# A change to a kernel

A Trainium2 kernel in Tile for eight cores. Each change is traced through the code before it is run; then its result is given, and at the end why.

## The inputs

From the reference program:

~~~python
D_MODEL = 2048
BATCH = 1
SEQ = 256
DEPTH = 2
CHUNK = 64
N_MIXERS = 2
N_HGRN_LAYERS = (DEPTH + 1) // 2
N_GMLP_LAYERS = DEPTH // 2
HGRN_EXPAND = 128
HGRN_HEADS = D_MODEL // HGRN_EXPAND
FORGET_DIM = HGRN_HEADS * HGRN_EXPAND
HGRN_HEAD_V = D_MODEL // HGRN_HEADS
HGRN_IN_WIDTH = 2 * FORGET_DIM + 2 * D_MODEL
GMLP_BLOCK = 128
GMLP_HALF = D_MODEL
GMLP_GROUPS = 16
GMLP_GROUP_DIM = GMLP_HALF // GMLP_GROUPS
D_FF = 4 * D_MODEL
NORM_EPS = 1e-6
kernel_name = "hgrn2_gmlp_interleaved_trunk"
_drawn_inputs = setup_float32
def setup_float32(seed: int = 0) -> dict:
    key = jax.random.key(0)
    ks = jax.random.split(key, 16)
    f32 = jnp.float32
    nrm = lambda k, shape, scale: jax.random.normal(k, shape, f32) * scale
    return {
        "x": nrm(ks[0], (BATCH, SEQ, D_MODEL), 1.0),
        "norm_mix": 1.0 + nrm(ks[1], (DEPTH, D_MODEL), 0.05),
        "norm_mlp": 1.0 + nrm(ks[2], (DEPTH, D_MODEL), 0.05),
        "final_norm": 1.0 + nrm(ks[3], (D_MODEL,), 0.05),
        "hgrn_w_in": nrm(ks[4], (N_HGRN_LAYERS, D_MODEL, HGRN_IN_WIDTH), D_MODEL ** -0.5),
        "hgrn_w_out": nrm(ks[5], (N_HGRN_LAYERS, D_MODEL, D_MODEL), D_MODEL ** -0.5),
        "hgrn_g_norm": 1.0 + nrm(ks[6], (N_HGRN_LAYERS, HGRN_HEAD_V), 0.05),
        "hgrn_lb_logits": nrm(ks[7], (DEPTH + 1, FORGET_DIM), 0.5),
        "gmlp_w_in": nrm(ks[8], (N_GMLP_LAYERS, D_MODEL, 2 * GMLP_HALF), D_MODEL ** -0.5),
        "gmlp_w_out": nrm(ks[9], (N_GMLP_LAYERS, GMLP_HALF, D_MODEL), GMLP_HALF ** -0.5),
        "gmlp_ln_gain": 1.0 + nrm(ks[10], (N_GMLP_LAYERS, GMLP_HALF), 0.05),
        "gmlp_ln_bias": nrm(ks[11], (N_GMLP_LAYERS, GMLP_HALF), 0.02),
        "gmlp_w_spatial": nrm(ks[12], (N_GMLP_LAYERS, GMLP_GROUPS, GMLP_BLOCK, GMLP_BLOCK), GMLP_BLOCK ** -0.5),
        "gmlp_b_spatial": 1.0 + nrm(ks[13], (N_GMLP_LAYERS, GMLP_GROUPS, GMLP_BLOCK), 0.1),
        "mlp_w1": nrm(ks[14], (DEPTH, D_MODEL, D_FF), D_MODEL ** -0.5),
        "mlp_w2": nrm(ks[15], (DEPTH, D_FF, D_MODEL), D_FF ** -0.5),
    }
def setup_float32(seed=0):
    import zlib
    import numpy as np
    out = dict(_drawn_inputs(seed))
    spreads = {}
    factors = {'gmlp_ln_gain': 3.694, 'gmlp_ln_bias': 8.0}
    for name, (base, spread) in spreads.items():
        noise = np.random.default_rng([zlib.crc32(name.encode()), seed]).standard_normal(out[name].shape)
        drawn = base * np.exp(spread * noise) if base else spread * noise
        out[name] = __import__('jax').numpy.asarray(drawn.astype(out[name].dtype))
    for name, factor in factors.items():
        out[name] = (out[name] * factor).astype(out[name].dtype)
    return out
def setup_inputs():
    return {k: jnp.asarray(v).astype(jnp.bfloat16) for k, v in setup_float32(0).items()}
~~~

## The kernel

This version passes the check below. Parts that the changes do not touch are left out, as marked.

~~~python
from concourse import mybir, masks
import concourse.bass as bass
import heapq
ACT = mybir.ActivationFunctionType
OP = mybir.AluOpType
F32 = mybir.dt.float32
BF16 = mybir.dt.bfloat16
I32 = mybir.dt.int32
AX = mybir.AxisListType
EPS = 1e-6
C8 = ("core_a", "core_b", "hbm")
def input_shard_spec():
    return {
        "norm_mlp": (None, C8),
        "final_norm": (C8,),
        "hgrn_w_out": (None, None, C8),
        "hgrn_lb_logits": (None, C8),
        "gmlp_w_out": (None, None, C8),
        "gmlp_ln_gain": (None, C8),
        "gmlp_ln_bias": (None, C8),
        "gmlp_w_spatial": (None, C8, None, None),
        "gmlp_b_spatial": (None, C8, None),
# ... lines 23 to 25 left out
def kernel(tc, ins, outs):
# ... lines 27 to 29 left out
    V, S, P, T = nc.vector, nc.scalar, nc.gpsimd, nc.tensor
    DEP = mybir.DependencyInfo(mybir.DependencyClass.Sync, mybir.DependencyReason.DATA)
# ... lines 32 to 34 left out
    def pump(n=1, gate=None):
        for _ in range(min(n, len(pend))):
            _, out_ap, in_ap, small = pend.pop(0)
            d = nc.sync.dma_start(out=out_ap, in_=in_ap)
            if small:
                continue
            if len(wq) >= st["pace"]:
                tc.add_manual_dep(d.ins, wq[-st["pace"]].ins.name, DEP, reason="pace")
            if gate is not None:
                tc.add_manual_dep(d.ins, gate.ins.name, DEP, reason="gate")
                gate = None
            wq.append(d)
    def need(key):
        while any(e[0] == key for e in pend):
            pump()
    def wdma(out_ap, in_ap, key=None, small=False):
        pend.append((key, out_ap, in_ap, small))
# ... lines 52 to 57 left out
    ):
        def mm():
            return pp.tile([128, 512], F32, name="mm", tag="mm", bufs=5)
        def sm():
            return pp.tile([128, 512], F32, name="sm", tag="sm", bufs=3)
        def smb():
            return pp.tile([128, 1024], BF16, name="smb", tag="sm", bufs=3)
        S.preload_act_table_set("natural_log_exp_and_others")
        rmx = ap.tile([18, 128], BF16, name="rmx")
        S.dma_start(out=rmx[0:16, :], in_=ins["norm_mix"][0, :].rearrange("(k p) -> k p", p=128))
        xf_t = wp.tile([128, 16384], BF16, name="xf", tag="W", bufs=3)
        xf = xf_t[:, 0:4096].rearrange("p (c h f) -> p c h f", c=2, h=2)
        for hf in range(2):
# ... lines 71 to 73 left out
        rows = ap.tile([32, 128], BF16, name="rows")
        R_MLP, R_LB, R_GN, R_LNG = 0, 4, 10, 11
        S.dma_start(out=rows[4:10, :], in_=ins["hgrn_lb_logits"][:, :].rearrange("l (m p) -> (l m) p", p=128))
        S.dma_start(out=rows[0:4, :], in_=ins["norm_mlp"][:, :].rearrange("l (m p) -> (l m) p", p=128))
        S.dma_start(out=rows[10:11, :], in_=ins["hgrn_g_norm"][:, :])
        S.dma_start(out=rows[11:13, :], in_=ins["gmlp_ln_gain"][:, :].rearrange("l (m p) -> (l m) p", p=128))
        w_in = wp.tile([128, 4, 16, 256], BF16, name="w_in", tag="W", bufs=3)
        def load_wo(src, name, ks=range(0, 16, 4), t=None):
            if t is None:
                t = wp.tile([128, 16, 256], BF16, name=name, tag="WO", bufs=2)
            for k in ks:
                wdma(t[:, k:k + 4, :], src[0, 128 * k:128 * (k + 4), :].rearrange("(k p) f -> p k f", p=128), name)
            return t
        def load_w1(l):
            t = wp.tile([128, 16, 1024], BF16, name=f"w1_{l}", tag="W", bufs=3)
            for c in range(0, 1024, 256):
                for k in range(0, 16, 4):
                    wdma(t[:, k:k + 4, c:c + 256],
                         ins["mlp_w1"][l, 128 * k:128 * (k + 4), c:c + 256].rearrange("(k p) f -> p k f", p=128), ("w1", l, c // 256))
            return t
        def load_w2(l):
            t = wp.tile([128, 8, 2048], BF16, name=f"w2_{l}", tag="W", bufs=3)
            for c in range(0, 2048, 256):
                for k in range(0, 8, 4):
                    wdma(t[:, k:k + 4, c:c + 256],
                         ins["mlp_w2"][l, 128 * k:128 * (k + 4), c:c + 256].rearrange("(k p) f -> p k f", p=128), ("w2", l, c // 256))
            return t
        xo = ap.tile([128, 2, 256], BF16, name="xo")
        for qi, qo in enumerate((1, 0, 2, 3)):
            if qi == 2:
                wdma(rmx[16:18, :], ins["norm_mix"][1, bass.ds(pid * 256, 256)].rearrange("(k p) -> k p", p=128), small=True)
                for hf in range(2):
                    wdma(xo[:, hf, :], ins["x"][0, 128 * hf:128 * hf + 128, bass.ds(pid * 256, 256)], small=True)
            for k in range(0, 16, 4):
                wdma(w_in[:, qi, k:k + 4, :],
                     ins["hgrn_w_in"][0, 128 * k:128 * (k + 4), bass.ds(pid * 256 + 2048 * qo, 256)].rearrange("(k p) f -> p k f", p=128))
        pump(99)
        w_out = load_wo(ins["hgrn_w_out"], "w_out")
        wsp = ap.tile([128, 2, 128], BF16, name="wsp")
        wdma(wsp[:], ins["gmlp_w_spatial"][0, :, :, :].rearrange("g t s -> t g s"), small=True)
        brow = ap.tile([1, 2, 128], BF16, name="brow")
        wdma(brow[:], ins["gmlp_b_spatial"][0:1, :, :], small=True)
        lnb = ap.tile([128, 256], BF16, name="lnb")
        wdma(lnb[:], ins["gmlp_ln_bias"][0:1, :].broadcast_to([128, 256]), small=True)
        grow = ap.tile([128, 256], BF16, name="grow")
        wdma(grow[:], ins["final_norm"][:].rearrange("(o f) -> o f", o=1).broadcast_to([128, 256]), small=True)
        w1 = [load_w1(0), None]
        w2 = [load_w2(0), None]
        pump(999)
        identb = ap.tile([128, 128], BF16, name="identb")
        masks.make_identity(nc, identb[:])
        hp_cm = tc.sbuf_pool(name="hg", bufs=1)
        onesb = ap.tile([128, 512], BF16, name="onesb")
        V.memset(onesb[:], 1.0)
        onesf = ap.tile([128, 128], F32, name="onesf")
        V.memset(onesf[:], 1.0)
        epst = ap.tile([128, 1], F32, name="epst")
        V.memset(epst[:], EPS)
        mhalf = ap.tile([128, 1], F32, name="mhalf")
        V.memset(mhalf[:], -0.5)
        mone = ap.tile([128, 1], F32, name="mone")
        V.memset(mone[:], -1.0)
        identf = ap.tile([128, 128], F32, name="identf")
        V.tensor_copy(out=identf[:], in_=identb[:])
        def halves(t):
            return [t[:, 2048 * hf:2048 * hf + 2048].rearrange("p (r f) -> p r f", r=8) for hf in range(2)]
        xs_t = [ap.tile([128, 4096], BF16, name=f"xs{i}") for i in range(3)]
        xs = [halves(t) for t in xs_t]
        xT = xs_t[1][:].rearrange("p (k t) -> p k t", k=16)
        xsm = [ap.tile([128, 8, 2], F32, name=f"xsm{i}") for i in range(11)]
        shared = [t[:] for t in xs_t] + [t[:] for t in xsm]
        with tc.collective(replica_groups=[list(range(8))], shared_outs=shared, sems=40) as cc:
            def ag(dst, src, **how):
                s = cc.sems[st["sem"]]
                st["sem"] += 1
                inc = cc.remote_dma_broadcast_einops(dst, src, remote_sem=s, **(how or {"repeat": "R p f -> S p R f"}))
                cc.wait_inc(s, inc, acquire=[dst])
            def a2a(dst, src):
                ag(dst, src, rearrange="R p S f -> S p R f")
            def small_send(src, n):
                t = xsm[st["sm"]]
                st["sm"] += 1
                ag(t[:, :, 0:n], src)
                return t[:, :, 0:n]
            def small_recv(t, n):
                r = ap.tile([128, n], F32, name="smr", tag="smr", bufs=8)
                V.tensor_reduce(out=r[:], in_=t.rearrange("p r n -> p n r"), axis=AX.X, op=OP.add)
                return r
            def bc_row(col, dst, eng=None):
                dg = ap.tile([128, 128], F32, name="dg", tag="dg", bufs=2)
                V.tensor_scalar(out=dg[:], in0=identf[:], scalar1=col, scalar2=None, op0=OP.mult)
                p_ = sm()
                T.matmul(p_[:, 0:128], lhsT=onesf[:], rhs=dg[:], start=True, stop=True)
                if eng is S:
                    S.activation(out=dst, in_=p_[:, 0:128], func=ACT.Copy)
                else:
                    V.tensor_copy(out=dst, in_=p_[:, 0:128])
            hp = hp_cm.__enter__()
            Et = [hp.tile([128, 2, 8, 128], BF16, name=f"Et{hf}") for hf in range(2)]
            for hf in range(2):
                V.memset(Et[hf][:], 0.0)
            os_ = [ap.tile([128, 256], BF16, name=f"os{hf}") for hf in range(2)]
            sct = [hp.tile([128, 2, 128], BF16, name=f"sct{hf}") for hf in range(2)]
            for hf in range(2):
                P.memset(sct[hf][:], 0.0)
            cmask = ap.tile([128, 2, 128], F32, name="cmask")
# ... lines 180 to 182 left out
            def warm_up(n):
                warm = warm0 if not st["w"] else sm()
                for _ in range(n):
                    T.matmul(warm[:, 0:512], lhsT=onesb[:, 0:128], rhs=onesb[:], start=True, stop=True)
            warm0 = mm()
            warm_up(4)
            prx = smb()
            T.transpose(prx[:, 0:16], rmx[0:16, :], identb[0:16, 0:16])
            pmx = ap.tile([128, 16], F32, name="pmx")
            V.tensor_copy(out=pmx[:], in_=prx[:, 0:16])
            pmx1 = ap.tile([128, 2], F32, name="pmx1")
            def g_mix(l, m):
                return pmx1[:, m:m + 1]
            ssp = ap.tile([128, 2, 2], F32, name="ssp")
            par = ap.tile([128, 13], F32, name="par")
            pr = sm()
            rc0 = ap.tile([128, 2], F32, name="rc0")
            rsb0 = ap.tile([128, 256], F32, name="rsb0")
            lbm = ap.tile([128, 2], F32, name="lbm")
            lbe = ap.tile([128, 3, 2], F32, name="lbe")
            lbs = ap.tile([128, 2], F32, name="lbs")
            lb = ap.tile([128, 2], F32, name="lb")
            oml = ap.tile([128, 2], F32, name="oml")
            SL = [slice(0, 128), slice(128, 256)]
            def rc_chain(hf):
                P.tensor_tensor(out=rc0[:, hf:hf + 1], in0=ssp[:, hf, 0:1], in1=ssp[:, hf, 1:2], op=OP.add)
                S.activation(out=rc0[:, hf:hf + 1], in_=rc0[:, hf:hf + 1], func=ACT.Ln, bias=epst[:], scale=1.0 / 2048)
                S.activation(out=rc0[:, hf:hf + 1], in_=rc0[:, hf:hf + 1], func=ACT.Exp, scale=-0.5)
            def rc_diag(hf):
                dg = ap.tile([128, 128], F32, name="dg", tag="dg", bufs=2)
                V.tensor_scalar(out=dg[:], in0=identf[:], scalar1=rc0[:, hf:hf + 1], scalar2=None, op0=OP.mult)
                return dg
            def rc_row(hf, dg):
                p_ = sm()
                T.matmul(p_[:, 0:128], lhsT=onesf[:], rhs=dg[:], start=True, stop=True)
                S.activation(out=rsb0[:, SL[hf]], in_=p_[:, 0:128], func=ACT.Copy)
            def params():
                lg = [par[:, R_LB + 2 * j:R_LB + 2 * j + 2] for j in range(3)]
                V.tensor_tensor(out=lbm[:], in0=lg[0], in1=lg[1], op=OP.max)
                V.tensor_tensor(out=lbm[:], in0=lbm[:], in1=lg[2], op=OP.max)
                for j in range(3):
                    P.tensor_tensor(out=lbe[:, j, :], in0=lg[j], in1=lbm[:], op=OP.subtract)
                S.activation(out=lbe[:], in_=lbe[:], func=ACT.Exp)
                P.tensor_tensor(out=lbs[:], in0=lbe[:, 0, :], in1=lbe[:, 1, :], op=OP.add)
                P.tensor_tensor(out=lbs[:], in0=lbs[:], in1=lbe[:, 2, :], op=OP.add)
                P.tensor_tensor(out=lbs[:], in0=lbs[:], in1=mone[:].to_broadcast([128, 2]), op=OP.pow)
                P.tensor_tensor(out=lb[:], in0=lbe[:, 0, :], in1=lbs[:], op=OP.mult)
                P.tensor_scalar(out=oml[:], in0=lb[:], scalar1=-1.0, scalar2=1.0, op0=OP.mult, op1=OP.add)
            def turn(n, ch, hf):
                px = smb() if n < 2 else pp.tile([128, 1024], BF16, name="mmb", tag="mm", bufs=5)
                for k in range(8):
                    T.transpose(px[:, 128 * k:128 * k + 128], xf[:, ch, hf, 128 * k:128 * k + 128], identb[:])
                warm_up(1)
                gx = pmx[:, 8 * ch:8 * ch + 8].unsqueeze(2).to_broadcast([128, 8, 128])
                V.tensor_tensor(out=xT[:, 8 * ch:8 * ch + 8, SL[hf]], in0=px[:].rearrange("p (k t) -> p k t", k=8), in1=gx, op=OP.mult)
                junk = ap.tile([128, 1024], BF16, name="junk", tag="junk", bufs=1)
                S.activation(out=junk[:], in_=xf[:, ch, hf, :], func=ACT.Square, accum_out=ssp[:, hf, ch:ch + 1])
# ... lines 240 to 243 left out
            dgs[0] = rc_diag(0)
            T.matmul(pr[:, 0:13], lhsT=rows[0:13, :], rhs=identb[0:13, 0:13], start=True, stop=True)
            S.activation(out=par[:], in_=pr[:, 0:13], func=ACT.Copy)
            turn(2, 0, 1)
            h0 = ap.tile([128, 2, 256], F32, name="h0", tag="h", bufs=3)
            h0g = ap.tile([128, 2, 256], F32, name="h0g", tag="hgp", bufs=1)
            def g_mlp(l, m):
                return par[:, R_MLP + 2 * l + m:R_MLP + 2 * l + m + 1]
            def own_columns():
                px = smb()
                for m in range(2):
                    for hf in range(2):
                        T.transpose(px[:, 256 * m + 128 * hf:256 * m + 128 * hf + 128], xo[:, hf, 128 * m:128 * m + 128], identb[:])
                S.activation(out=h0[:].rearrange("p m t -> p (m t)"), in_=px[:, 0:512], func=ACT.Copy)
                pr = sm()
                T.matmul(pr[:, 0:2], lhsT=rmx[0:18, :], rhs=identb[0:18, 16:18], start=True, stop=True)
                S.activation(out=pmx1[:], in_=pr[:, 0:2], func=ACT.Copy)
            def own_gain():
                for m in range(2):
                    P.tensor_scalar(out=h0g[:, m, :], in0=h0[:, m, :], scalar1=g_mlp(0, m), scalar2=None, op0=OP.mult)
            def ht(name, dt=F32):
                return hp.tile([128, 2, 256], dt, name=name, tag=name, bufs=1)
            def proj(ps, q_, kts, hf, heads):
                for kt in kts:
                    for h in heads:
                        o = ps[h][:, 0:128] if len(ps) == 2 else ps[0][:, 128 * h:128 * h + 128]
                        mmul(o, lhsT=w_in[:, q_, kt, 128 * h:128 * h + 128], rhs=xT[:, kt, SL[hf]], start=(kt == 0), stop=(kt == 15))
            def evac(dst, ps, hf):
                sl = SL[hf]
                if len(ps) == 2:
                    for h in range(2):
                        V.tensor_tensor(out=dst[:, h, sl], in0=ps[h][:, 0:128], in1=rsb0[:, sl], op=OP.mult)
                else:
                    V.tensor_tensor(out=dst[:, :, sl], in0=ps[0][:, 0:256].rearrange("p (h t) -> p h t", h=2),
                                    in1=rsb0[:, sl].unsqueeze(1).to_broadcast([128, 2, 128]), op=OP.mult)
            def mmi(ps, kts, hf):
                for kt in kts:
                    mmul(ps[:, 0:256], lhsT=xT[:, kt, SL[hf]], rhs=w_in[:, 2, kt, :], start=(kt == 0), stop=(kt == 15))
# ... lines 282 to 289 left out
            vt = hp.tile([128, 2, 256], BF16, name="vt")
            kd = hp.tile([128, 2, 128], BF16, name="kd")
            kdt = hp.tile([128, 2, 128], BF16, name="kdt")
            SA = hp.tile([128, 2, 128], BF16, name="SA")
            qi_ = hp.tile([128, 2, 128], BF16, name="qi_")
            def f_evac(hf):
                sl = SL[hf]
                evac(fs, pf[hf], hf)
                V.tensor_scalar(out=fs[:, :, sl], in0=fs[:, :, sl], scalar1=-9.9, scalar2=None, op0=OP.max)
            def f_logs(hf):
                sl = SL[hf]
                S.activation(out=e1[:, :, sl], in_=fs[:, :, sl], func=ACT.Exp, scale=-1.0)
                S.activation(out=L1[:, :, sl], in_=e1[:, :, sl], func=ACT.Ln, bias=1.0)
                P.tensor_tensor(out=u[:, :, sl], in0=fs[:, :, sl], in1=L1[:, :, sl], op=OP.add)
            def f_logs2(hf):
                for h in range(2):
                    S.activation(out=M1[:, h, SL[hf]], in_=e1[:, h, SL[hf]], func=ACT.Ln, bias=1.0, scale=lb[:, h:h + 1])
            def scans(hf):
                for h in range(2):
                    V.tensor_tensor_scan(out=b[:, h, SL[hf]], data0=M1[:, h, SL[hf]], data1=L1[:, h, SL[hf]], initial=0.0, op0=OP.add, op1=OP.subtract)
                (P if hf else V).tensor_tensor(out=bp[:, :, SL[hf]], in0=b[:, :, SL[hf]], in1=u[:, :, SL[hf]], op=OP.add)
            def decay(hf, i2):
                t0 = 128 * hf
                n = 32 * (i2 + 1)
                D = hp.tile([128, 2, 2, 128], F32, name="D", tag="D", bufs=2)
                r = b[:, :, t0 + 32 * i2 + 7:t0 + 32 * i2 + 24:16].unsqueeze(3).to_broadcast([128, 2, 2, n])
                q_ = bp[:, :, t0:t0 + n].unsqueeze(2).to_broadcast([128, 2, 2, n])
                V.tensor_tensor(out=D[:, :, :, 0:n], in0=r, in1=q_, op=OP.subtract)
                return lambda: S.activation(out=Et[hf][:, :, 2 * i2:2 * i2 + 2, 0:n], in_=D[:, :, :, 0:n], func=ACT.Exp)
            def q_evac(hf):
                sl = SL[hf]
                evac(qs, pq[hf], hf)
                V.tensor_scalar(out=qc[:, :, sl], in0=qs[:, :, sl], scalar1=-40.0, scalar2=None, op0=OP.max)
            def q_logs(hf):
                sl = SL[hf]
                S.activation(out=qc[:, :, sl], in_=qc[:, :, sl], func=ACT.Exp, scale=-1.0)
                S.activation(out=Lq[:, :, sl], in_=qc[:, :, sl], func=ACT.Ln, bias=1.0)
            def q_arg1(hf):
                sl = SL[hf]
                V.tensor_tensor(out=A1[:, :, sl], in0=b[:, :, sl], in1=Lq[:, :, sl], op=OP.subtract)
            def q_arg2(hf):
                sl = SL[hf]
                V.tensor_tensor(out=A2[:, :, sl].rearrange("p h (i j) -> p h i j", j=16), in0=A1[:, :, sl].rearrange("p h (i j) -> p h i j", j=16),
                                in1=b[:, :, 128 * hf + 7:128 * hf + 128:16].unsqueeze(3).to_broadcast([128, 2, 8, 16]), op=OP.subtract)
            def q_exp(hf):
                S.activation(out=A2[:, :, SL[hf]], in_=A2[:, :, SL[hf]], func=ACT.Exp)
            def q_tilde(hf):
                sl = SL[hf]
                for h in range(2):
                    V.scalar_tensor_tensor(out=qt[:, h, sl], in0=qs[:, h, sl], scalar=oml[:, h:h + 1], in1=A2[:, h, sl], op0=OP.mult, op1=OP.mult)
            def g_evac(hf):
                sl = SL[hf]
                evac(gs, pg[hf], hf)
                V.tensor_scalar(out=gc[:, :, sl], in0=gs[:, :, sl], scalar1=-40.0, scalar2=None, op0=OP.max)
            def g_logs(hf):
                sl = SL[hf]
                S.activation(out=gc[:, :, sl], in_=gc[:, :, sl], func=ACT.Exp, scale=-1.0)
                S.activation(out=Lg[:, :, sl], in_=gc[:, :, sl], func=ACT.Ln, bias=1.0)
            def scores(hf):
                psc = sm()
                for h in range(2):
                    for i in range(8):
                        T.matmul(psc[:, 128 * h + 16 * i:128 * h + 16 * i + 16], lhsT=Et[hf][:, h, i, :],
                                 rhs=qt[:, h, 128 * hf + 16 * i:128 * hf + 16 * i + 16], start=True, stop=True)
                V.copy_predicated(out=sct[hf][:].rearrange("p h t -> p (h t)"), mask=cmask[:].rearrange("p h t -> p (h t)").bitcast(I32), data=psc[:, 0:256])
            def vout(hf, pv):
                S.activation(out=vt[:, hf, :], in_=pv[:, 0:256], func=ACT.Copy, scale=rc0[:, hf:hf + 1])
            def attend(hf):
                po = sm()
                for h in range(2):
                    T.matmul(po[:, 128 * h:128 * h + 128], lhsT=vt[:, hf, 128 * h:128 * h + 128], rhs=sct[hf][:, h, :], start=True, stop=(hf == 0))
                    if hf == 1:
                        T.matmul(po[:, 128 * h:128 * h + 128], lhsT=SA[:, h, :], rhs=qi_[:, h, :], start=False, stop=True)
                sq = hp.tile([128, 256], BF16, name="sq", tag="sq", bufs=2)
                S.activation(out=sq[:], in_=po[:, 0:256], func=ACT.Square)
                return po, sq
            def norm_log(sq):
                pb = sm()
                T.matmul(pb[:, 0:256], lhsT=onesb[:, 0:128], rhs=sq[:], start=True, stop=True)
                Lo = hp.tile([128, 2, 128], F32, name="Lo", tag="Lo", bufs=1)
                S.activation(out=Lo[:].rearrange("p h t -> p (h t)"), in_=pb[:, 0:256], func=ACT.Ln, bias=epst[:], scale=1.0 / 128)
                return Lo
            def gated(hf, po):
                t1 = hp.tile([128, 2, 128], F32, name="t1", tag="t1", bufs=1)
                V.scalar_tensor_tensor(out=t1[:], in0=po[:, 0:256].rearrange("p (h t) -> p h t", h=2), scalar=par[:, R_GN:R_GN + 1], in1=gs[:, :, SL[hf]], op0=OP.mult, op1=OP.mult)
                return t1
            def norm_exp(hf, Lo):
                V.scalar_tensor_tensor(out=Lo[:], in0=Lo[:], scalar=0.5, in1=Lg[:, :, SL[hf]], op0=OP.mult, op1=OP.add)
                S.activation(out=Lo[:], in_=Lo[:], func=ACT.Exp, scale=-1.0)
            def o_out(hf, t1, Lo):
                V.tensor_tensor(out=os_[hf][:].rearrange("p (h t) -> p h t", h=2), in0=t1[:], in1=Lo[:], op=OP.mult)
                ag(xs[0][hf], os_[hf][:])
            clk = {"t": 0.0, "n": 0}
            heap = []
            class Task:
                def __init__(self, gen, at):
                    self.gen, self.done, self.val = gen, False, None
                    heapq.heappush(heap, (at, clk["n"], self))
                    clk["n"] += 1
            def run_due():
                while heap and heap[0][0] <= clk["t"]:
                    at, _, t = heapq.heappop(heap)
                    try:
                        d = next(t.gen)
                        heapq.heappush(heap, (at + d, clk["n"], t))
                        clk["n"] += 1
                    except StopIteration as e:
                        t.done, t.val = True, e.value
            def spend(us):
                clk["t"] += us
                run_due()
            def spawn(gen, delay=0.0):
                return Task(gen, clk["t"] + delay)
            def join(t):
                while not t.done:
                    clk["t"] = max(clk["t"], heap[0][0])
                    run_due()
                return t.val
            def kslice(t, kt):
                return t[:, kt // 2, 128 * (kt % 2):128 * (kt % 2) + 128]
            def sumsq(h, sl):
                sqt = ap.tile([128, 2, 128], BF16, name="sqt", tag="sqt", bufs=2)
                S.activation(out=sqt[:], in_=h[:, :, sl], func=ACT.Square)
                yield 1.2
                p_ = sm()
                for m in range(2):
                    T.matmul(p_[:, 0:1], lhsT=sqt[:, m, :], rhs=onesb[:, 0:1], start=(m == 0), stop=(m == 1))
                c = ap.tile([128, 1], F32, name="ssc", tag="ssc", bufs=8)
                V.tensor_copy(out=c[:], in_=p_[:, 0:1])
                return small_send(c[:], 1)
            def ms_eps(ss):
                r = ap.tile([128, 1], F32, name="mse", tag="mse", bufs=8)
                V.tensor_scalar(out=r[:], in0=ss, scalar1=1.0 / 2048, scalar2=EPS, op0=OP.mult, op1=OP.add)
                return r
            def rsqrt_col(ss):
                r = ms_eps(ss)
                q = ap.tile([128, 1], F32, name="rsq", tag="rsq", bufs=8)
                P.tensor_tensor(out=q[:], in0=r[:], in1=mhalf[:], op=OP.pow)
                return q
            def out_proj_pe(W, src):
                need("w_out" if W is w_out else "wgo")
                pw = [mm(), mm()]
                for m in range(2):
                    out_proj_part(W, src, pw, m)
                    spend(1.05)
                return pw
            def out_proj_part(W, src, pw, m):
                for kt in range(16):
                    mmul(pw[m][:, 0:128], lhsT=W[:, kt, 128 * m:128 * m + 128], rhs=kslice(src, kt), start=(kt == 0), stop=(kt == 15))
            def out_proj_post(pw, hold, holdg, gain, hf, hnew, dst, after):
                sl = SL[hf]
                hg = ap.tile([128, 256], BF16, name="hg", tag="hg", bufs=4)
# ... lines 442 to 444 left out
                for m in range(2):
                    V.tensor_tensor(out=hnew[:, m, sl], in0=pw[m][:, 0:128], in1=hold[:, m, sl], op=OP.add)
                yield 2.0
                t = yield from sumsq(hnew, sl)
                yield 6.0
                r = ms_eps(small_recv(t, 1)[:])
                V.reciprocal(out=r[:], in_=r[:])
                yield 1.2
                return (yield from after(r, hf))
            def s2_row(r, hf):
                s2 = ap.tile([128, 128], F32, name="s2", tag="s2", bufs=2)
                dg = ap.tile([128, 128], F32, name="dg", tag="dg", bufs=2)
                V.tensor_scalar(out=dg[:], in0=identf[:], scalar1=r[:], scalar2=None, op0=OP.mult)
                for m in range(2):
                    P.tensor_scalar(out=h1g[:, m, SL[hf]], in0=h1[:, m, SL[hf]], scalar1=g_mix(1, m), scalar2=None, op0=OP.mult)
                yield 1.5
                p_ = sm()
                T.matmul(p_[:, 0:128], lhsT=onesf[:], rhs=dg[:], start=True, stop=True)
                S.activation(out=s2[:], in_=p_[:, 0:128], func=ACT.Copy)
                return s2
            def mlp_up(W, src):
                aT = ap2.tile([128, 8, 128], BF16, name="aT", tag="aT", bufs=2)
                def evac(f, n, p_):
                    r = ap2.tile([128, 256], F32, name="rl", tag="rl", bufs=2)
                    S.activation(out=r[:, 0:128 * n], in_=p_[:, 0:128 * n], func=ACT.Relu)
                    V.tensor_tensor(out=aT[:, f:f + n, :].rearrange("p a t -> p (a t)"), in0=r[:, 0:128 * n], in1=r[:, 0:128 * n], op=OP.mult)
                def quarter(c):
                    need(("w1", 0 if W is w1[0] else 1, c))
                    for f in (2 * c, 2 * c + 1):
                        if f % 2 == 0 or f == 7:
                            p_ = mm()
                        o = 128 * (f % 2) if f < 6 else 0
                        for kt in range(16):
                            mmul(p_[:, o:o + 128], lhsT=W[:, kt, 128 * f:128 * f + 128], rhs=kslice(src, kt), start=(kt == 0), stop=(kt == 15))
                        if f >= 6:
                            evac(f, 1, p_)
                        elif f % 2 == 1:
                            evac(f - 1, 2, p_)
                        spend(1.05)
                return aT, quarter
            def mlp_up_all(W, src):
                aT, q = mlp_up(W, src)
                for c in range(4):
                    q(c)
                return aT
            def mlp_down(aT, pt, part):
                W = w2[0]
                for c in range(8):
                    need(("w2", 0, c))
                ptf = pt[:].rearrange("p s f -> p (s f)")
                groups = [((0,), (1,))] + [((2, 3),)] + [(tuple(range(c, c + 4)),) for c in (4, 8)] + [((12, 13),), ((14, 15),)]
                for gi in part:
                    banks = [(cts, mm()) for cts in groups[gi]]
                    n = 0
                    if len(banks) == 2:
                        for k in range(8):
                            for cts, p_ in banks:
                                mmul(p_[:, 0:128], lhsT=W[:, k, 128 * cts[0]:128 * cts[0] + 128], rhs=aT[:, k, :], start=(k == 0), stop=(k == 7))
                        spend(1.05)
                    else:
                        cts, p_ = banks[0]
                        for j, ct in enumerate(cts):
                            for k in range(8):
                                mmul(p_[:, 128 * j:128 * j + 128], lhsT=W[:, k, 128 * ct:128 * ct + 128], rhs=aT[:, k, :], start=(k == 0), stop=(k == 7))
                            if j % 2 == 1:
                                spend(1.05)
                    for bi, (cts, p_) in enumerate(banks):
                        w = 128 * len(cts)
                        o = ptf[:, 128 * cts[0]:128 * cts[0] + w]
                        if (gi + bi) % 2 == 0:
                            S.activation(out=o, in_=p_[:, 0:w], func=ACT.Copy)
                        else:
                            V.tensor_copy(out=o, in_=p_[:, 0:w])
            def new_ptk():
                return ap2.tile([128, 8, 128], BF16, name="ptk", tag="ptk", bufs=2)
            def fin_down(aT, pt, part, s0, n, eng):
                W = w2[1][:].rearrange("p k (s m f) -> p k s m f", s=8, m=2)
                for c in range(s0, s0 + n):
                    need(("w2", 1, c))
                p_ = mm()
                for k in range(8):
                    mmul(p_[:, 0:128 * n], lhsT=aT[:, k, :], rhs=W[:, k, s0:s0 + n, part, :], start=(k == 0), stop=(k == 7))
                    if k == 3 and n == 4:
                        spend(1.05)
                spend(1.05)
                o = pt[:, s0:s0 + n, :].rearrange("p s f -> p (s f)")
                if eng is S:
                    S.activation(out=o, in_=p_[:, 0:128 * n], func=ACT.Copy)
                else:
                    V.tensor_copy(out=o, in_=p_[:, 0:128 * n])
            def rs_sum(rs, s2, on_pe):
                sm_ = ap2.tile([128, 2, 128], F32, name="rsum", tag="rsum", bufs=1)
                s2b = s2[:].unsqueeze(1).to_broadcast([128, 2, 128])
                if on_pe:
                    p_ = sm()
                    for r in range(8):
                        T.matmul(p_[:, 0:256], lhsT=identb[:], rhs=rs[:, r, :], start=(r == 0), stop=(r == 7))
                    V.tensor_tensor(out=sm_[:], in0=p_[:, 0:256].rearrange("p (m t) -> p m t", m=2), in1=s2b, op=OP.mult)
                else:
                    V.tensor_reduce(out=sm_[:].rearrange("p m t -> p (m t)"), in_=rs.rearrange("p r f -> p f r"), axis=AX.X, op=OP.add)
                    V.tensor_tensor(out=sm_[:], in0=sm_[:], in1=s2b, op=OP.mult)
                return sm_
            h1 = ap.tile([128, 2, 256], F32, name="h1", tag="h", bufs=3)
            h1g = ap.tile([128, 2, 256], F32, name="h1g", tag="hgp3", bufs=1)
            tk1 = []
            st["w"] = 1
            A, B = 0, 1
            K16 = range(16)
            pf, pq, pg = [None, None], [None, None], [None, None]
            pf[A] = [mm(), mm()]
            proj(pf[A], 0, range(4), A, (0, 1))
            rc_row(A, dgs[0])
            params()
            turn(3, 1, 1)
            proj(pf[A], 0, range(4, 16), A, (0, 1))
            f_evac(A)
            f_logs(A)
            f_logs2(A)
            rc_chain(1)
            pf[B] = [mm()]
# ... lines 565 to 637 left out
            pw = [mm(), mm()]
            out_proj_part(w_out, xs[0][A], pw, 0)
            out_proj_part(w_out, xs[0][A], pw, 1)
            tk1.append(spawn(out_proj_post(pw, h0, h0g, lambda m: g_mlp(0, m), A, h1, xs[2][A], s2_row)))
            run_due()
            pk = smb()
            for h in range(2):
                T.transpose(pk[:, 128 * h:128 * h + 128], kd[:, h, :], identb[:])
            V.tensor_copy(out=kdt[:].rearrange("p h s -> p (h s)"), in_=pk[:, 0:256])
            V.tensor_tensor(out=qi_[:], in0=qs[:, :, SL[B]], in1=A1[:, :, SL[B]], op=OP.mult)
            g_evac(B)
            scores(B)
            pS = sm()
            for h in range(2):
                T.matmul(pS[:, 128 * h:128 * h + 128], lhsT=kdt[:, h, :], rhs=vt[:, 0, 128 * h:128 * h + 128], start=True, stop=True)
            for h in range(2):
                V.tensor_scalar(out=SA[:, h, :], in0=pS[:, 128 * h:128 * h + 128], scalar1=oml[:, h:h + 1], scalar2=None, op0=OP.mult)
            poB, sqB = attend(B)
            g_logs(B)
            LoB = norm_log(sqB)
            t1B = gated(B, poB)
            norm_exp(B, LoB)
            o_out(B, t1B, LoB)
            S.preload_act_table_set("gelu_and_others")
            hp_cm.__exit__(None, None, None)
            ap2_cm = tc.sbuf_pool(name="ap2", bufs=1)
            ap2 = ap2_cm.__enter__()
            wg = ap2.tile([128, 2, 16, 256], BF16, name="wg")
            for qi, qo in enumerate((1, 0)):
                for k in range(0, 16, 4):
                    wdma(wg[:, qi, k:k + 4, :],
                         ins["gmlp_w_in"][0, 128 * k:128 * (k + 4), bass.ds(pid * 256 + 2048 * qo, 256)].rearrange("(k p) f -> p k f", p=128), ("wg", qi))
            wgo = load_wo(ins["gmlp_w_out"], "wgo")
            w1[1] = load_w1(1)
            w2[1] = load_w2(1)
            st["pace"] = 3
            pump(999)
            h2 = ap.tile([128, 2, 256], F32, name="h2", tag="h", bufs=3)
            h2g = ap.tile([128, 2, 256], F32, name="h2g", tag="hgp", bufs=1)
            def post0(hf, pt):
                sl = SL[hf]
                a2a(xs[1][hf], pt[:])
                yield 3.4
                s2 = join(tk1[hf])
                sm_ = rs_sum(xs[1][hf], s2, hf == 0)
                yield 1.5 if hf == 0 else 2.6
                hg = ap.tile([128, 256], BF16, name="hg", tag="hg", bufs=4)
                for m in range(2):
                    V.scalar_tensor_tensor(out=hg[:, 128 * m:128 * m + 128], in0=sm_[:, m, :], scalar=g_mix(1, m), in1=h1g[:, m, sl], op0=OP.mult, op1=OP.add)
                ag(xs[0][hf], hg[:])
                V.tensor_tensor(out=h2[:, :, sl], in0=sm_[:], in1=h1[:, :, sl], op=OP.add)
                yield 0.5
                t = yield from sumsq(h2, sl)
                for m in range(2):
                    P.tensor_scalar(out=h2g[:, m, sl], in0=h2[:, m, sl], scalar1=g_mlp(1, m), scalar2=None, op0=OP.mult)
                yield 3.0
                return rsqrt_col(small_recv(t, 1)[:])
            def new_pt():
                return ap2.tile([128, 8, 256], BF16, name="pt", tag="pt", bufs=1)
            wsT = ap.tile([128, 2, 128], BF16, name="wsT")
            addT = ap.tile([128, 2, 128], F32, name="addT")
            def gparams():
                pw_ = smb()
                for g in range(2):
                    T.transpose(pw_[:, 128 * g:128 * g + 128], wsp[:, g, :], identb[:])
                V.tensor_copy(out=wsT[:].rearrange("p g t -> p (g t)"), in_=pw_[:, 0:256])
                V.memset(wsT[64:128, :, 0:64], 0.0)
                yield 2.0
                pa = sm()
                for g in range(2):
                    T.matmul(pa[:, 128 * g:128 * g + 128], lhsT=lnb[:, 128 * g:128 * g + 128], rhs=wsT[:, g, :], start=True, stop=False)
                    T.matmul(pa[:, 128 * g:128 * g + 128], lhsT=onesb[0:1, 0:128], rhs=brow[:, g, :], start=False, stop=True)
                V.tensor_copy(out=addT[:].rearrange("p g t -> p (g t)"), in_=pa[:, 0:256])
            gms = [ap.tile([128, 256], BF16, name=f"gms{hf}") for hf in range(2)]
            def gmlp_in(hf, rc):
                src = xs[0][hf]
                need(("wg", 0))
                pv = mm()
                for kt in range(16):
                    mmul(pv[:, 0:256], lhsT=kslice(src, kt), rhs=wg[:, 0, kt, :], start=(kt == 0), stop=(kt == 15))
                    if kt == 7:
                        spend(1.05)
                spend(1.05)
                need(("wg", 1))
                pu = mm()
# ... lines 723 to 725 left out
                for m in range(2):
                    for kt in range(16):
                        mmul(pu[:, 128 * m:128 * m + 128], lhsT=wg[:, 1, kt, 128 * m:128 * m + 128], rhs=kslice(src, kt), start=(kt == 0), stop=(kt == 15))
                    if m == 0:
                        spend(1.05)
                u_ready.append(1)
                spend(1.05)
                return tk
            def gmlp_mix(hf, rc, pv, pu, u_ready):
                zv = ap2.tile([128, 256], F32, name="zv", tag="zv", bufs=2)
                stt = ap.tile([128, 2], F32, name="stt", tag="stt", bufs=2)
                S.activation(out=zv[:], in_=pv[:, 0:256], func=ACT.Gelu, scale=rc[:], accum_out=stt[:, 0:1])
                jk = ap.tile([128, 1024], BF16, name="jk", tag="junk", bufs=1)
                S.activation(out=jk[:, 0:256], in_=zv[:], func=ACT.Square, accum_out=stt[:, 1:2])
                t = small_send(stt[:], 2)
                rb = ap2.tile([128, 128], F32, name="rb", tag="rb", bufs=2)
                dg = ap.tile([128, 128], F32, name="dg", tag="dg", bufs=2)
                V.tensor_scalar(out=dg[:], in0=identf[:], scalar1=rc[:], scalar2=None, op0=OP.mult)
                yield 0.6
                p_ = sm()
                T.matmul(p_[:, 0:128], lhsT=onesf[:], rhs=dg[:], start=True, stop=True)
                V.tensor_copy(out=rb[:], in_=p_[:, 0:128])
                yield 1.5
                sr = small_recv(t, 2)
                mu = ap.tile([128, 2], F32, name="mu", tag="mu", bufs=2)
                V.tensor_scalar(out=mu[:], in0=sr[:], scalar1=1.0 / 2048, scalar2=None, op0=OP.mult)
                nm2 = ap.tile([128, 1], F32, name="nm2", tag="nm2", bufs=2)
                V.scalar_tensor_tensor(out=nm2[:], in0=mu[:, 0:1], scalar=-1.0, in1=mu[:, 0:1], op0=OP.mult, op1=OP.mult)
                va = ap.tile([128, 1], F32, name="va", tag="va", bufs=2)
                V.tensor_tensor(out=va[:], in0=mu[:, 1:2], in1=nm2[:], op=OP.add)
                V.tensor_scalar(out=va[:], in0=va[:], scalar1=0.0, scalar2=EPS, op0=OP.max, op1=OP.add)
                rv = ap.tile([128, 1], F32, name="rv", tag="rv", bufs=2)
                P.tensor_tensor(out=rv[:], in0=va[:], in1=mhalf[:], op=OP.pow)
                while not u_ready:
                    yield 0.5
                ut = ap2.tile([128, 2, 128], F32, name="ut", tag="ut", bufs=1)
                V.tensor_tensor(out=ut[:], in0=pu[:, 0:256].rearrange("p (m t) -> p m t", m=2), in1=rb[:].unsqueeze(1).to_broadcast([128, 2, 128]), op=OP.mult)
                S.activation(out=ut[:], in_=ut[:], func=ACT.Gelu)
                vn = ap2.tile([128, 256], BF16, name="vn", tag="vn", bufs=2)
                V.tensor_scalar(out=vn[:], in0=zv[:], scalar1=mu[:, 0:1], scalar2=rv[:], op0=OP.subtract, op1=OP.mult)
                yield 1.6
                pm = sm()
                for g in range(2):
                    T.matmul(pm[:, 128 * g:128 * g + 128], lhsT=vn[:, 128 * g:128 * g + 128], rhs=wsT[:, g, :], start=True, stop=True)
                mx = ap2.tile([128, 2, 128], F32, name="mx", tag="mx", bufs=1)
                for g in range(2):
                    V.scalar_tensor_tensor(out=mx[:, g, :], in0=pm[:, 128 * g:128 * g + 128], scalar=par[:, R_LNG + g:R_LNG + g + 1], in1=addT[:, g, :], op0=OP.mult, op1=OP.add)
                V.tensor_tensor(out=gms[hf][:].rearrange("p (g t) -> p g t", g=2), in0=mx[:], in1=ut[:], op=OP.mult)
                ag(xs[1][hf], gms[hf][:])
                yield 3.0
            h3 = ap.tile([128, 2, 256], F32, name="h3", tag="h", bufs=3)
            h3t = ap.tile([128, 2, 256], F32, name="h3t", tag="hgp2", bufs=1)
            tk3 = [None, None]
            def tok_major(r, hf):
                p_ = sm()
                for m in range(2):
                    T.transpose(p_[:, 128 * m:128 * m + 128], h3[:, m, SL[hf]], identf[:])
                S.activation(out=h3t[:, hf, :], in_=p_[:, 0:256], func=ACT.Copy)
                return r
                yield
            def gout(hf):
                pw = out_proj_pe(wgo, xs[1][hf])
                tk3[hf] = spawn(out_proj_post(pw, h2, h2g, lambda m: g_mlp(1, m), hf, h3, xs[2][hf], tok_major))
                run_due()
            def dpart(i, hf, p):
                o = 2048 * hf + 1024 * p
                return xs_t[i][:, o:o + 1024].rearrange("p (r f) -> p r f", r=8)
            def post1(hf, pt, p, ssf):
                rs = dpart(0, hf, p)
                a2a(rs, pt[:])
                yield 2.6
                r = join(tk3[hf])
                if hf == 1:
                    acc = sm()[:, 0:128]
                    for k in range(8):
                        T.matmul(acc, lhsT=identb[:], rhs=rs[:, k, :], start=(k == 0), stop=(k == 7))
                else:
                    acc_t = ap2.tile([128, 128], F32, name="acc", tag="acc", bufs=1)
                    acc = acc_t[:]
                    V.tensor_reduce(out=acc, in_=rs.rearrange("p r f -> p f r"), axis=AX.X, op=OP.add)
                    yield 1.2
                h4 = ap2.tile([128, 128], F32, name="h4", tag="h4", bufs=1)
                V.scalar_tensor_tensor(out=h4[:], in0=acc, scalar=r[:], in1=h3t[:, hf, 128 * p:128 * p + 128], op0=OP.mult, op1=OP.add)
                fo = ap2.tile([128, 128], BF16, name="fo", tag="fo", bufs=2)
                V.tensor_tensor(out=fo[:], in0=h4[:], in1=grow[:, 128 * p:128 * p + 128], op=OP.mult)
                jk = ap.tile([128, 1024], BF16, name="jk", tag="junk", bufs=1)
                S.activation(out=jk[:, 0:128], in_=h4[:], func=ACT.Square, accum_out=ssf[:, p:p + 1])
                t = small_send(ssf[:], 2) if p == 1 else None
                ag(dpart(1, hf, p), fo[:])
                return t
            def store(hf, t):
                sr = ap.tile([128, 1], F32, name="fss", tag="fss", bufs=2)
                V.tensor_reduce(out=sr[:], in_=t.rearrange("p r n -> p (r n)"), axis=AX.X, op=OP.add)
                rc = rsqrt_col(sr[:])
                yield 2.0
                ot = ap2.tile([128, 8, 2, 128], BF16, name="ot", tag="pt", bufs=1)
                for r0 in (0, 4):
                    for p in range(2):
                        src = dpart(1, hf, p)[:, r0:r0 + 4, :]
                        if (r0, p) == (4, 0):
                            S.activation(out=ot[:, r0:r0 + 4, p, :], in_=src, func=ACT.Copy, scale=rc[:])
                        else:
                            V.tensor_scalar(out=ot[:, r0:r0 + 4, p, :], in0=src, scalar1=rc[:], scalar2=None, op0=OP.mult)
                    (S if r0 else nc.sync).dma_start(out=out[0, 128 * hf:128 * hf + 128, 256 * r0:256 * r0 + 1024], in_=ot[:, r0:r0 + 4, :, :].rearrange("p r m f -> p (r m f)"))
            ssf = [ap.tile([128, 2], F32, name=f"ssf{hf}") for hf in range(2)]
            aA, qA = mlp_up(w1[0], xs[2][0])
            qA(0)
            qA(1)
            pw = out_proj_pe(w_out, xs[0][1])
            tk1.append(spawn(out_proj_post(pw, h0, h0g, lambda m: g_mlp(0, m), 1, h1, xs[2][1], s2_row)))
            run_due()
            qA(2)
            qA(3)
            spawn(gparams())
            pA = new_pt()
            mlp_down(aA, pA, range(6))
            aB, qB = mlp_up(w1[0], xs[2][1])
            k0A = spawn(post0(0, pA))
            run_due()
            qB(0)
            qB(1)
            qB(2)
            qB(3)
            pB = new_pt()
            kgA = gmlp_in(0, join(k0A))
            mlp_down(aB, pB, range(4))
            join(kgA)
            gout(0)
            mlp_down(aB, pB, (4, 5))
            k0B = spawn(post0(1, pB))
            run_due()
            aA = mlp_up_all(w1[1], xs[2][0])
            kgB = gmlp_in(1, join(k0B))
            p0, p1 = new_ptk(), new_ptk()
            fin_down(aA, p0, 0, 0, 4, S)
            fin_down(aA, p1, 1, 0, 4, V)
            join(kgB)
            gout(1)
            fin_down(aA, p0, 0, 4, 4, S)
            k1 = spawn(post1(0, p0, 0, ssf[0]))
            run_due()
            fin_down(aA, p1, 1, 4, 4, V)
            k2 = spawn(post1(0, p1, 1, ssf[0]))
            run_due()
            aB = mlp_up_all(w1[1], xs[2][1])
            join(k1)
            kS = spawn(store(0, join(k2)))
            p0, p1 = new_ptk(), new_ptk()
            fin_down(aB, p0, 0, 0, 4, S)
            fin_down(aB, p0, 0, 4, 4, V)
            k1 = spawn(post1(1, p0, 0, ssf[1]))
            run_due()
            fin_down(aB, p1, 1, 0, 4, S)
            fin_down(aB, p1, 1, 4, 2, S)
            fin_down(aB, p1, 1, 6, 2, V)
            join(kS)
            k2 = spawn(post1(1, p1, 1, ssf[1]))
            join(k1)
            join(spawn(store(1, join(k2))))
            ap2_cm.__exit__(None, None, None)
~~~

## The check

Each version is built for the chip and then run in the instruction-level simulator with its race detector on. The run must end, and the outputs must be finite and agree with the reference within bounds. A version can fail by a data race, a semaphore race, a deadlock, NaN or inf, wrong values, a read of memory that it has not written, or a refusal by the build. The simulator fills memory that was never written with NaN and refuses most reads of bytes that still belong to an earlier tile. Tile gives a tile its slot at its first write; tiles of one tag take their slots in the order in which the code first writes them, while other ready work may be reordered; a deadlock over slots is found when the kernel is built.

## Change 1, to the kernel above

~~~diff
--- before.py
+++ after.py
@@ -109,6 +109,8 @@
                      ins["hgrn_w_in"][0, 128 * k:128 * (k + 4), bass.ds(pid * 256 + 2048 * qo, 256)].rearrange("(k p) f -> p k f", p=128))
         pump(99)
         w_out = load_wo(ins["hgrn_w_out"], "w_out")
+        w1 = [load_w1(0), None]
+        w2 = [load_w2(0), None]
         wsp = ap.tile([128, 2, 128], BF16, name="wsp")
         wdma(wsp[:], ins["gmlp_w_spatial"][0, :, :, :].rearrange("g t s -> t g s"), small=True)
         brow = ap.tile([1, 2, 128], BF16, name="brow")
@@ -117,8 +119,6 @@
         wdma(lnb[:], ins["gmlp_ln_bias"][0:1, :].broadcast_to([128, 256]), small=True)
         grow = ap.tile([128, 256], BF16, name="grow")
         wdma(grow[:], ins["final_norm"][:].rearrange("(o f) -> o f", o=1).broadcast_to([128, 256]), small=True)
-        w1 = [load_w1(0), None]
-        w2 = [load_w2(0), None]
         pump(999)
         identb = ap.tile([128, 128], BF16, name="identb")
         masks.make_identity(nc, identb[:])
@@ -492,7 +492,7 @@
                 for c in range(8):
                     need(("w2", 0, c))
                 ptf = pt[:].rearrange("p s f -> p (s f)")
-                groups = [((0,), (1,))] + [((2, 3),)] + [(tuple(range(c, c + 4)),) for c in (4, 8)] + [((12, 13),), ((14, 15),)]
+                groups = [((0,), (1,))] + [((2, 3),)] + [((4, 5, 6, 7),)] + [((c, c + 1),) for c in (8, 10, 12, 14)]
                 for gi in part:
                     banks = [(cts, mm()) for cts in groups[gi]]
                     n = 0
@@ -524,9 +524,9 @@
                 p_ = mm()
                 for k in range(8):
                     mmul(p_[:, 0:128 * n], lhsT=aT[:, k, :], rhs=W[:, k, s0:s0 + n, part, :], start=(k == 0), stop=(k == 7))
-                    if k == 3 and n == 4:
-                        spend(1.05)
-                spend(1.05)
+                    if k == 3 and n >= 3:
+                        spend(0.26 * n)
+                spend(0.26 * n if n >= 3 else 0.53 * n)
                 o = pt[:, s0:s0 + n, :].rearrange("p s f -> p (s f)")
                 if eng is S:
                     S.activation(out=o, in_=p_[:, 0:128 * n], func=ACT.Copy)
@@ -677,10 +677,10 @@
             def post0(hf, pt):
                 sl = SL[hf]
                 a2a(xs[1][hf], pt[:])
-                yield 3.4
+                yield 3.4 if hf else 3.1
                 s2 = join(tk1[hf])
-                sm_ = rs_sum(xs[1][hf], s2, hf == 0)
-                yield 1.5 if hf == 0 else 2.6
+                sm_ = rs_sum(xs[1][hf], s2, True)
+                yield 1.5
                 hg = ap.tile([128, 256], BF16, name="hg", tag="hg", bufs=4)
                 for m in range(2):
                     V.scalar_tensor_tensor(out=hg[:, 128 * m:128 * m + 128], in0=sm_[:, m, :], scalar=g_mix(1, m), in1=h1g[:, m, sl], op0=OP.mult, op1=OP.add)
@@ -800,7 +800,7 @@
                     for k in range(8):
                         T.matmul(acc, lhsT=identb[:], rhs=rs[:, k, :], start=(k == 0), stop=(k == 7))
                 else:
-                    acc_t = ap2.tile([128, 128], F32, name="acc", tag="acc", bufs=1)
+                    acc_t = ap2.tile([128, 128], F32, name="acc", tag="acc", bufs=2)
                     acc = acc_t[:]
                     V.tensor_reduce(out=acc, in_=rs.rearrange("p r f -> p f r"), axis=AX.X, op=OP.add)
                     yield 1.2
@@ -838,7 +838,7 @@
             qA(3)
             spawn(gparams())
             pA = new_pt()
-            mlp_down(aA, pA, range(6))
+            mlp_down(aA, pA, range(7))
             aB, qB = mlp_up(w1[0], xs[2][1])
             k0A = spawn(post0(0, pA))
             run_due()
@@ -851,7 +851,7 @@
             mlp_down(aB, pB, range(4))
             join(kgA)
             gout(0)
-            mlp_down(aB, pB, (4, 5))
+            mlp_down(aB, pB, (4, 5, 6))
             k0B = spawn(post0(1, pB))
             run_due()
             aA = mlp_up_all(w1[1], xs[2][0])
@@ -859,12 +859,14 @@
             p0, p1 = new_ptk(), new_ptk()
             fin_down(aA, p0, 0, 0, 4, S)
             fin_down(aA, p1, 1, 0, 4, V)
+            fin_down(aA, p0, 0, 4, 3, S)
             join(kgB)
             gout(1)
-            fin_down(aA, p0, 0, 4, 4, S)
+            fin_down(aA, p1, 1, 4, 3, V)
+            fin_down(aA, p0, 0, 7, 1, S)
             k1 = spawn(post1(0, p0, 0, ssf[0]))
             run_due()
-            fin_down(aA, p1, 1, 4, 4, V)
+            fin_down(aA, p1, 1, 7, 1, V)
             k2 = spawn(post1(0, p1, 1, ssf[0]))
             run_due()
             aB = mlp_up_all(w1[1], xs[2][1])
~~~

### Trace

**Step 1. The hunks in order.**
- Hunks 1 and 2: `load_w1(0)` and `load_w2(0)` move ahead of the small loads `wsp`, `brow`, `lnb`, `grow`. Touches the order in `pend`, the sync queue and tag W.
- Hunk 3: `groups` in `mlp_down` grows from 6 to 7 entries. Touches mm banks and columns of `pt`.
- Hunk 4: `spend` amounts in `fin_down`. Touches only the build-time clock.
- Hunk 5: `post0` sums on PE for both halves and yields 3.1 or 3.4, then 1.5. Touches tag sm and `xs[1][1]`.
- Hunk 6: `acc` gets two slots, 512 B more in `ap2`.
- Hunks 7 and 8: callers pass `range(7)` and `(4, 5, 6)`.
- Hunk 9: `fin_down` for `aA` is split 4 + 3 + 1 and moved around `gout(1)`.

**Step 2. Load order.** Question: can the small loads, now behind `w2_0`, close a cycle? Tag W has three slots: `xf`, `w_in`, `w1_0`; the fourth tile `w2_0` needs one released. The earliest candidate is `xf`, read by `turn`. Sync work behind the waiting `w2_0` DMAs is now `wsp`, `brow`, `lnb`, `grow`. `turn` reads `xf`, `identb` and `pmx`, and through `warm_up` `onesb`, which VectorE memsets; `pmx` comes from `rmx[0:16, :]`, loaded by `S.dma_start`. The later `rmx[16:18, :]` and `xo` loads leave at `pump(99)`, ahead. The four small tiles are first read in `gparams` and `post1`. No cycle is visible. The paced entries in `wq` keep their relative order, since `small` entries `continue` before `wq.append(d)`. `w1` and `w2` are both bound before `mlp_up`.

**Step 3. Column coverage.** By hand, group 0 is columns 0 and 1 in two banks, group 1 is (2, 3), group 2 is (4..7), and groups 3 to 6 are (8, 9), (10, 11), (12, 13), (14, 15). For `aA`, `range(7)` writes all sixteen. For `aB`, `range(4)` writes 0..9 and `(4, 5, 6)` writes 10..15 before `post0(1, pB)` is spawned. There is no third caller. Group 2 is 512 fp32, one full bank, and a pair is 256. Each column chain starts at k == 0 and is closed before its neighbour starts in the same bank. That matters because a start clears the bank's bits, as the Trainium skill's PSUM page says; finished columns keep their data. Nothing is missed.

**Step 4. mm slots in `mlp_down(aB, ...)`.** `pv` and `pu` of `gmlp_mix(0)` may be live, leaving three slots. Group 0 takes two, group 1 one; group 2 needs a release, and group 0's banks are copied out straight after their matmuls. Spends up to group 3's first write are 1.05 + 1.05 + 2.1, as before. A two-column group then spends 1.05 once. The remaining three groups run after `join(kgA)`, so every reader of `pv` and `pu` is already emitted.

**Step 5. PE sum for half 1.** `rs_sum(xs[1][1], s2, True)` takes one sm tile. The eight matmuls have bf16 `identb` as lhsT and `rs[:, r, :]`, [128, 256], into `p_[:, 0:256]`, start at r == 0, stop at r == 7. VectorE then reads one PSUM input plus `s2b` in SBUF, which is legal. No yield lies between the sm allocation and its read, so the slot is not held across another task. `s2` comes from `join(tk1[1])`; that task was spawned before and never joins anything, so the nested `run_due` can finish it.

Could a remote core overwrite `xs[1][1]` while PE reads it? The next writer is `ag(xs[1][hf], gms[hf][:])`. A sender's `gms` needs `xs[0][1]`, gathered from every core's `hg`, and each `hg` is computed from `sm_`, which needs that core's PE sum finished. The data chain orders the overwrite.

**Step 6. `fin_down` with n = 3 and n = 1.** `W[:, k, 4:7, part, :]` is [128, 3, 128] against 384 output columns; `7:8` gives [128, 1, 128] against 128. Both stay in a bank. `need` keys run over 4..6 and 7, inside `range(0, 2048, 256)`'s eight chunks. `p0` receives slots 0..3, 4..6, 7 from `part` 0, and `p1` the same from `part` 1. Both are complete before their `post1`: `fin_down(aA, p0, 0, 7, 1, S)` precedes `k1`, and the p1 counterpart precedes `k2`. The last half still uses n = 4 and 2; there `0.53 * n` gives 1.06.

**Step 7. mm slots around `join(kgB)`.** `gmlp_in(1)` leaves `pv` and `pu`, and three `fin_down` calls now come before the join instead of two. Five tiles fit the five slots even if neither `pv` nor `pu` is free. `gout(1)` takes two more after the join, when all readers are emitted. `aA` lives through slot 7; `aB` of layer 1 needs the slot of layer 0's `aB`, whose last reader, group 6, is earlier. No slot cycle.

**Step 8. `k1` against `k2`.** Take `k1` spawned at t = 0. It yields 2.6. The n = 1 call spends 0.53, so `k2` starts at 0.53 and is due at 3.13. `k1` reduces into `acc` at 2.6 and yields until 3.8; `k2` reduces at 3.13, while the first `acc` is still to be read. One slot would have made `k2`'s write wait ahead of `k1`'s read on VectorE; `bufs=2` gives each its own. `k1` writes `ssf[:, 0:1]` at 3.8 and `k2` sends `ssf[:]` at 4.33, so the first column is written. `run_due` orders by `at`, with equal delays, so `k1` stays first. `tk3[0]`, spawned before a whole `mlp_up_all`, has no reason to upset this. `h4` has one slot but no yield between write and last read.

**Step 9. Remote reuse in the last phase.** `dpart(0, 0, p)` overlays `xs[0][0]`, read by `gmlp_in(0)`; senders need layer-1 `aA`, hence every core's `gms` of half 0, which uses both `pv` and `pu`. `dpart(1, 0, p)` lies in half 0, while the reordered `gout(1)` reads half 1. The shift in time does not expose a reader. Collective call counts are unchanged, so `cc.sems` and the eleven `xsm` tiles suffice.

**Step 10. Space.** Printed tiles, in bytes per partition: `wp` 98304 + 16384 = 114688; `ap` about 58208; `ap2` 39424 before and 39936 after. The sum is 212832 against about 208 KiB. Unprinted `ap` tiles could add to this, so the margin is not settled here. Against that, the earlier `hg` pool has printed tiles of 19456 plus left-out `ht` tiles of 1024 to 2048 each, so the peak may lie there instead. The deciding lines are left out.

**Step 11. Weighing.** Hidden parts of `gmlp_in` and `out_proj_post` are not altered. No ordering, coverage or slot fault was found. The riskiest new access is `k2`'s `acc` while `k1`'s is live, closed by `tag="acc", bufs=2`. The residual doubt is the 512 B of space. The forecast is a pass.

Verdict before the run: it passes the check (chance of passing: 84 in 100).

### Result

The version passed the check.

## Why change 1 passed

A near version deadlocked:

~~~text
concourse.bass_interp.DeadlockException: Deadlock detected!
Tile acc_2179 (needed by I-2180, InstTensorReduce from kernel.py::805) is waiting for a slot of tag 'acc' (without tag= or offset=, a tile's tag is its name) of pool 'ap2' (bufs=1); all of that tag's slots are held by acc_2160.
If the tiles on a line above must be live at the same time, raise bufs= for their tag or give some of them another tag.
Core 0, ins I-2199, InstTensorTensor from kernel.py::470 deadlocked waiting for instruction I-2180, InstTensorReduce from kernel.py::805 to start in instruction I-2199
[cut]
~~~

From that version to this one:

~~~diff
--- before.py
+++ after.py
@@ -801,5 +801,5 @@
                         T.matmul(acc, lhsT=identb[:], rhs=rs[:, k, :], start=(k == 0), stop=(k == 7))
                 else:
-                    acc_t = ap2.tile([128, 128], F32, name="acc", tag="acc", bufs=1)
+                    acc_t = ap2.tile([128, 128], F32, name="acc", tag="acc", bufs=2)
                     acc = acc_t[:]
                     V.tensor_reduce(out=acc, in_=rs.rearrange("p r f -> p f r"), axis=AX.X, op=OP.add)
~~~

The place nearest to breaking is `acc` in `post1`. `k1` and `k2` now differ by one `fin_down` of n = 1, which spends 0.53. With `k1` spawned at 0, its `tensor_reduce` is due at 2.6 and its read of `acc` at 3.8; `k2` reduces at 3.13. The clock reaches 2.63, 3.68 and 4.73 inside `mlp_up_all`, so the code emits reduce, reduce, read, read on VectorE.

With `bufs=1` the second reduce needs the slot held until the first `scalar_tensor_tensor`, emitted behind it. The message states the slot wait: acc_2179 for I-2180 waits, acc_2160 holds the only slot, and I-2199 waits for I-2180 to start. Line 470, counted back from the hunk header at 492, is the `aT` multiply in `mlp_up`'s `evac`, emitted at 3.68 behind the second reduce. The printed lines of the message do not name the blocked release, but in the code the only reader of `k1`'s `acc` is its `scalar_tensor_tensor`.

`bufs=2` gives the second reduce its own slot. The old kernel had `bufs=1` but a whole n = 4 `fin_down` between the spawns: 2.10, so `k2` reduced at 4.70, after the read at 3.8. The deciding rule is that the one slot comes free only after the first tile's last read, and that this read is held on VectorE behind the write that waits for the slot; the message gives the slot wait and the holder.

On a chip. No chip run of this version is shown, and a pass in the simulator leaves that open.

The trace in hindsight. The forecast was right. Step 8 decided it: 2.6, 3.13, 3.8 and 4.33 recount correctly, and it foresaw that one slot would make `k2`'s write wait ahead of `k1`'s read. The sums of step 10 hold: 114688 + 58208 + 39936 = 212832, with each small `ap` tile rounded up to 32 bytes. Its comparison with the `hg` pool was a guess about left-out `ht` tiles; the pass settles the space doubt for this build. The mm and sm slot orders of steps 4, 5 and 7 are likewise borne out by the build and the run.

To carry over. When a change shortens the scheduled distance between two spawned tasks that share a tag, list the emission times of each write and last read: if the second write comes before the first tile's last read on the same engine, and the engine keeps that order, the tag needs a slot for each, or one of the tiles needs another tag, or the tasks must be spaced again.
